# A change to a kernel

A Trainium2 kernel in raw Bass. Each change is traced through the code before it is run; then its result is given, and at the end why.

## The inputs

From the reference program:

~~~python
D_MODEL = 1024
BATCH = 1
SEQ = 256
DEPTH = 2
GRID_W = 64
ROPE_THETA = 10000.0
BLK = 128
N_BRANCH = 4
HEAD_DIM = 64
BRANCH_W = 512
LN_EPS = 1e-5
NEG_INF = -1e30
SWA_HEADS = 8
SWA_KV_HEADS = 2
SWA_WINDOW = 128
MLA_HEADS = 8
MLA_Q_RANK = 384
MLA_KV_RANK = 256
MLA_NOPE = 64
MLA_ROPE = 32
MLA_V = 64
DIFF_HEADS = 4
DIFF_QK = 64
DIFF_V = 128
NAT_HEADS = 8
NAT_KR_MAX = 8
NAT_KC = 16
PEER_HEADS = 8
PEER_NKEYS = 128
PEER_EXPERTS = PEER_NKEYS * PEER_NKEYS
PEER_DKEY = 256
PEER_TOPK = 16
PEER_TOK_BLK = 128
DN_ALPHA = (2 * DEPTH) ** 0.25
DN_BETA = (8 * DEPTH) ** -0.25
IN_WIDTHS = (
    SWA_HEADS * HEAD_DIM, SWA_KV_HEADS * HEAD_DIM, SWA_KV_HEADS * HEAD_DIM,
    MLA_Q_RANK, MLA_KV_RANK, MLA_ROPE,
    DIFF_HEADS * 2 * DIFF_QK, DIFF_HEADS * 2 * DIFF_QK, DIFF_HEADS * DIFF_V,
    NAT_HEADS * HEAD_DIM, NAT_HEADS * HEAD_DIM, NAT_HEADS * HEAD_DIM,
)
IN_SPLITS = tuple(int(v) for v in np.cumsum(IN_WIDTHS)[:-1])
D_IN = int(sum(IN_WIDTHS))
D_FF = 2816
def setup_inputs(seed=0):
    out = dict(first_inputs(seed))
    for name, value in second_inputs(seed + 1).items():
        if name != "x":
            out[name + "_2"] = value
    return out
def setup_inputs(seed=0):
    import zlib
    import numpy as np
    out = dict(_drawn_inputs(seed))
    spreads = {}
    factors = {'ada_b': 4.914,
     'swa_sink': 8.0,
     'mla_q_norm': 8.0,
     'mla_q_up': 7.953,
     'mla_kv_norm': 8.0,
     'mla_kv_up': 3.57,
     'diff_lambda_q1': 8.0,
     'diff_lambda_k1': 8.0,
     'diff_lambda_q2': 8.0,
     'diff_lambda_k2': 8.0,
     'diff_subln': 8.0,
     'nat_rpb': 8.0,
     'w_gate': 2.84,
     'ada_b_2': 3.763,
     'norm_mix_2': 8.0,
     'norm_ffn_2': 6.911,
     'gdn_norm_2': 8.0,
     'pool_scale_2': 2.851,
     'att_q_norm_2': 8.0,
     'att_k_norm_2': 8.0,
     'ffn_conv_b_2': 24.926}
    for name, (base, spread) in spreads.items():
        noise = np.random.default_rng([zlib.crc32(name.encode()), seed]).standard_normal(out[name].shape)
        drawn = base * np.exp(spread * noise) if base else spread * noise
        out[name] = jnp.asarray(drawn.astype(out[name].dtype))
    for name, factor in factors.items():
        out[name] = (out[name] * factor).astype(out[name].dtype)
    return out
~~~

## The kernel

This version passes the check below. Parts that the changes do not touch are left out, as marked.

~~~python
import itertools
import math
from contextlib import ExitStack, contextmanager
import concourse.bass as bass
from concourse import mybir
F32 = mybir.dt.float32
U32 = mybir.dt.uint32
FR = mybir.dt.float32r
ACT = mybir.ActivationFunctionType
ALU = mybir.AluOpType
AX = mybir.AxisListType
REDUCE = bass.bass_isa.ReduceOp
P = 128
D = 1024
T = 256
# ... lines 16 to 22 left out
QA, KA, VA, CQ, CKV, KR, QC, KC, VC, QD, KDN, VD, D_IN = (
# ... lines 24 to 32 left out
    def __init__(self, engine, sem, base=0):
        self.engine, self.sem, self.base, self.n = engine, sem, base, 0
# ... lines 35 to 38 left out
class Stage:
    def __init__(self, nc, name, stack):
        self.nc, self.name, self.stack, self.sems = nc, name, stack, []
    def sb(self, name, shape, dt=F32):
        return self.stack.enter_context(self.nc.sbuf_tensor(f"{self.name}_{name}", shape, dt))
    def ps(self, name, shape, dt=F32):
        return self.stack.enter_context(self.nc.psum_tensor(f"{self.name}_{name}", shape, dt))
# ... lines 46 to 66 left out
class Ahead:
    def __init__(self, nc, stack, name, shapes, slots, sources=None, tiles=None, side="left"):
        self.sources = sources
        def tile(n, shape):
            return stack.enter_context(nc.sbuf_tensor(f"{name}_{n}", shape, F32, side=side))
# ... lines 72 to 105 left out
    K = 4
# ... lines 107 to 133 left out
        self.begun = s.sem("mod_begun")
# ... lines 135 to 174 left out
class TurnedNorm:
# ... lines 176 to 185 left out
        self.scale = s.sb("norm_scale", [P, KD])
# ... lines 187 to 198 left out
    def turn_rows(self, pe):
        pe.wait_ge(self.row_in, 16)
        pe.transpose(self.ps[:, 0, 0, 0:2 * KD], self.rows[:], self.g.ident[0:2 * KD, 0:2 * KD]).then_inc(self.row_turned, 1)
# ... lines 202 to 237 left out
    def first_rows(self, act):
        act.wait_ge(self.rstd_done, 1)
        act.activation(self.u[:, 0], self.x[:, 0], ACT.Identity, bias=0.0 if self.rms else self.minus[:],
                       scale=self.rstd[:, 0]).then_inc(self.u_done[0], 1)
# ... lines 242 to 258 left out
    def half_on_act(self, act, b, h):
        act.wait_ge(self.turned, 2 * b + h + 1)
        act.wait_ge(self.cols_done, 1)
        for k in range(4 * h, 4 * h + 4):
            ins = act.activation(self.uT[:, k, b * P:(b + 1) * P], self.ps[:, b, k], ACT.Identity, bias=self.cols[:, k:k + 1],
                                 scale=self.scale[:, k:k + 1])
# ... lines 265 to 275 left out
def first_norm(nc, name, g, consts, c_all, x_in, ada_w, ada_b, x, uP, memory, ahead):
    WIDE, HK, UNITS = 512, KD // 2, 2 * D // 512
    ON_VECTOR, ON_TENSOR = (0, 1), (2, 3)
    with stage(nc, name) as s:
# ... lines 280 to 297 left out
        with nc.Block() as block:
# ... lines 299 to 314 left out
            def _(pe):
# ... lines 316 to 336 left out
                pe.transpose(ps_c[:, 2 * KD:4 * KD], bias[:], g.ident[0:2 * KD, 0:2 * KD]).then_inc(bias_turned, 1)
# ... lines 338 to 350 left out
            def _(act):
                act.dma_start(g.ident[:], consts[0]).then_inc(ident_in, 16)
# ... lines 353 to 359 left out
                for j in range(2):
                    act.wait_ge(row_summed, j + 1)
                    act.activation(row[:, j], ps_r[0:1, j], ACT.Copy).then_inc(row_done, 1)
# ... lines 363 to 402 left out
def turn_in(pe, ps, src, chunks, ident, ready, turned, first=0):
    bank = first
# ... lines 405 to 412 left out
    bank = first
# ... lines 414 to 435 left out
class EndHead:
# ... lines 437 to 472 left out
    def last_root(self, act):
        act.wait_ge(self.spread_done, 1)
        act.activation(self.sd[:, 1, 0:1], self.var[:, 1, 0:1], ACT.Sqrt, bias=self.eps[:, 0:1], scale=1.0 / D).then_inc(self.root_done[0], 1)
# ... lines 476 to 483 left out
    def spread(self, act, b, j):
# ... lines 485 to 488 left out
        act.activation(self.sd[:, b, j:j + 1], self.var[:, b, j:j + 1], ACT.Sqrt, bias=self.eps[:, j:j + 1],
                       scale=1.0 / D).then_inc(self.root_done[j], 1)
# ... lines 491 to 508 left out
    def rows(self, act, b):
        act.wait_ge(self.factors_done, b + 1)
        act.activation(self.r[:, b], self.x[:, b], ACT.Identity, bias=0.0 if self.rms else self.shift[:, b:b + 1],
                       scale=self.rstd[:, b, 1:2]).then_inc(self.norm.u_done[b], 2)
# ... lines 513 to 517 left out
def project_and_prepare(nc, name, g, xP, pre, partsP, proj, scratch, join, qsw, q_gain, kv_gain, q_up, kv_up, mq, mkv, kcat, rope64, rope32):
# ... lines 519 to 524 left out
    with stage(nc, name) as s:
# ... lines 526 to 550 left out
        with nc.Block() as block:
            @block.sync
            def _(sync):
# ... lines 554 to 556 left out
                for q in range(pre.slots, CHUNKS * HALVES):
# ... lines 558 to 565 left out
                    if q == 7:
                        sync.dma_start(proj[:, :, q_at:kv_at], rows_first(q_up)[:, 0:TB]).then_inc(up_in[0], 16)
                        sync.dma_start(q_last[:], rows_first(q_up)[:, TB]).then_inc(up_in[0], 16)
                    if q == 9:
                        sync.dma_start(proj[:, :, kv_at:], rows_first(kv_up)).then_inc(up_in[1], 16)
# ... lines 571 to 623 left out
            def _(act):
                def copy_out(n):
                    act.wait_ge(pieces.used, n * HALVES + (HALVES + 2))
                    act.activation(proj[:, :, IN_AT[n] + FRESH[n].start:IN_AT[n] + NW], ps[:, n % 2, :, FRESH[n]], ACT.Copy).then_inc(copied, 1)
                def ups_out(b):
                    for bank, (dst, width) in enumerate(((mq, QW), (mq, QW), (mkv, KVW), (mkv, KVW))):
                        h = bank % 2
                        act.wait_ge(mm_done, 4 * b + bank + 1)
                        act.activation(dst[:, b, h * width:(h + 1) * width], ps_h[:, bank, 0:width], ACT.Copy).then_inc(up_done, 1)
# ... lines 633 to 776 left out
def attend(nc, name, g, proj, qsw, mq, mkv, kcat, out, masks, nat_rows, sink_row, lams_rows, lam_init, subln_row, outP, then_load):
# ... lines 778 to 812 left out
    with stage(nc, name) as s:
# ... lines 814 to 824 left out
        qkT = s.sb("qkT", [P, 2, 2, 2 * T])
# ... lines 826 to 836 left out
        ps_t = s.ps("ps_t", [P, 512])
        ps_s = s.ps("ps_s", [P, 2, 4, T])
        ps_p = s.ps("ps_p", [P, 4 * 2 * P])
        ps_o = s.ps("ps_o", [P, 4, P])
# ... lines 841 to 844 left out
        turned, qkT_done, qk_done = s.sem("turned"), s.sem("qkT_done"), s.sem("qk_done")
# ... lines 846 to 854 left out
        with nc.Block() as block:
# ... lines 856 to 872 left out
            def _(pe):
                def turn(i, j):
                    kind, h = STEPS[i]
                    rows = MLA_QK if kind == "mla" else P
                    if j < blocks(kind):
                        n = turned_before[i] + j
                        if n >= 1:
                            pe.wait_ge(qkT_done, n)
# ... lines 881 to 885 left out
                def scores(i):
                    kind, h = STEPS[i]
                    pe.wait_ge(qkT_done, turned_before[i + 1])
# ... lines 889 to 911 left out
                def weigh(i):
# ... lines 913 to 918 left out
                    for t in range(4):
                        for kb in range(TB):
                            mm = pe.matmul(ps_o[:, t, 0:dv], pT[:, i % 2, (2 * t + kb) * P:(2 * t + kb + 1) * P],
                                           values(kind, h, t // 2, kb), start=kb == 0, stop=kb == TB - 1)
                    mm.then_inc(pv_done, 1)
                def late_turn(i):
# ... lines 925 to 933 left out
                    for c in range(4):
                        mm = pe.transpose(ps_p[:, c * P:(c + 1) * P], out[:, b, at + c * P:at + (c + 1) * P], g.ident[:])
# ... lines 936 to 951 left out
                for b in range(TB):
                    for c in range(4):
                        mm = pe.transpose(ps_s[:, b, :, :].rearrange("p a b -> p (a b)")[:, c * P:(c + 1) * P],
                                          out[:, b, at + c * P:at + (c + 1) * P], g.ident[:])
                    mm.then_inc(final_turned, 1)
            @block.scalar
            def _(act):
                def turn_copy(i):
# ... lines 960 to 963 left out
                    for j in range(blocks(kind)):
                        act.wait_ge(turned, turned_before[i] + j + 1)
                        if kind == "nat":
                            act.activation(qkT[0:rows, i % 2, j, 0:T], ps_t[0:rows, 0:T], ACT.Copy, scale=scale_of(kind))
                            act.activation(qkT[0:rows, i % 2, j, T:], ps_t[0:rows, T:], ACT.Copy).then_inc(qkT_done, 1)
                        else:
                            act.activation(qkT[0:rows, i % 2, j], ps_t[0:rows], ACT.Copy).then_inc(qkT_done, 1)
                def exps(i):
# ... lines 972 to 975 left out
                    for t in range(4):
# ... lines 977 to 982 left out
                        else:
                            ins = act.activation(prob[:, i % 2, t, 0:T], ps_s[:, i % 2, t], ACT.Exp,
                                                 bias=nmax[:, i % 2, t:t + 1], scale=scale_of(kind),
                                                 accum_out=total[:, i % 4, t:t + 1])
                    ins.then_inc(exp_done, 1)
                def probs_copy(i):
# ... lines 989 to 991 left out
                    act.activation(pT[:, i % 2, HALF:], ps_p[:, HALF:], ACT.Copy).then_inc(pT_act_done, 1)
                def late_out(i):
# ... lines 994 to 996 left out
                    outP.write_hi(act, (slice(None), slice(c0, c0 + 4), slice(b * P, (b + 1) * P)),
                                  ps_p[:, 0:HALF].rearrange("p (c t) -> p c t", t=P)).then_inc(late_hi, 1)
# ... lines 999 to 1019 left out
            def _(dve):
# ... lines 1021 to 1026 left out
                def lambdas():
                    dve.wait_ge(row_in, 16 * 6)
                    for j in range(2):
                        link(dve.tensor_tensor_reduce(out=lprod[:], in0=lvec[:, 2 * j], in1=lvec[:, 2 * j + 1], scale=1.0,
# ... lines 1031 to 1037 left out
                def maxima(i):
# ... lines 1039 to 1042 left out
                    if kind in MASKED:
# ... lines 1044 to 1048 left out
                        for t in range(4):
# ... lines 1050 to 1053 left out
                            ins = dve.tensor_tensor_reduce(out=logit[:, i % 2, t, 0:T], in0=ps_s[:, i % 2, t], in1=m,
                                                           scale=scale_of(kind) if kind == "swa" else 1.0,
# ... lines 1056 to 1062 left out
                def probs_copy(i):
# ... lines 1064 to 1066 left out
                    dve.tensor_copy(pT[:, i % 2, 0:HALF], ps_p[:, 0:HALF]).then_inc(pT_done, 1)
                def finish(i):
# ... lines 1069 to 1071 left out
                    if kind == "diff":
                        link(dve.tensor_tensor(dtmp[:], ps_o[:], rtot[:, i % 2].unsqueeze(2).to_broadcast([P, 4, P]), ALU.mult))
# ... lines 1074 to 1076 left out
                    else:
                        for hh in range(2):
                            at = BR[kind] + head_of(kind, h, hh) * 64
                            ins = dve.tensor_tensor(out[:, :, at:at + 64], ps_o[:, 2 * hh:2 * hh + 2, 0:64],
# ... lines 1081 to 1098 left out
                def late_out(i):
# ... lines 1100 to 1102 left out
                    outP.write_lo(dve, (slice(None), slice(c0, c0 + 4), slice(b * P, (b + 1) * P)),
                                  ps_p[:, 0:HALF].rearrange("p (c t) -> p c t", t=P)).then_inc(late_free, 1)
# ... lines 1105 to 1150 left out
        self.begun = s.sem("mod_begun")
# ... lines 1152 to 1189 left out
def merge_and_project(nc, name, g, uP, oP, pre, merged, mod, out_w, x, gate_row, ln_rows, row, uT, ahead, memory):
# ... lines 1191 to 1194 left out
    with stage(nc, name) as s:
# ... lines 1196 to 1213 left out
        with nc.Block() as block:
# ... lines 1215 to 1238 left out
            def _(pe):
                def turn_half(h):
                    for b in range(TB):
                        for c in range(4):
                            at = (4 * h + c) * P
                            mm = pe.transpose(ps_b[:, h, b, c * P:(c + 1) * P], merged[:, b, at:at + P], g.ident[:])
# ... lines 1245 to 1286 left out
                stay_awake(pe, ps_g[:, 0, 0, 0:T], g.ident[:], x[:, 0, 0:T], 13)
                norm.turn(pe, 1)
                stay_awake(pe, ps_g[:, 0, 0, 0:T], g.ident[:], x[:, 0, 0:T], 2)
# ... lines 1290 to 1434 left out
class Begun:
# ... lines 1436 to 1445 left out
    def turn(self, pe, b, bank):
        for c in range(4):
            at = (self.chunks.start + c) * P
            mm = pe.transpose(bank[:, c * P:(c + 1) * P], self.src[:, b, at:at + P], self.g.ident[:])
# ... lines 1450 to 1463 left out
    def weights_low(self, dve, n, k):
        q = self.order[n]
        dve.wait_ge(self.w_hi, n * Pieces.K + k + 1)
        dve.wait_ge(self.pre.loaded[q], 16)
        at = (slice(None), slice(k, k + 1))
        self.parts[n].write_lo(dve, at, self.pre.tiles[q][0][at]).then_inc(self.w_split, 1)
# ... lines 1470 to 1477 left out
def turn_project_norm(nc, name, g, begun, x, gate_row, row, gain_cols, uP, uT, ahead):
    NW, LATE = 512, 1 - begun.early
    src, srcP, pre, y = begun.src, begun.srcP, begun.pre, begun.y
    with stage(nc, name) as s:
# ... lines 1482 to 1486 left out
        ps_t = s.ps("ps_t", [P, TB, 2, 4 * P])
        res = GatedSum(s, x, y, gate_row)
        norm = TurnedNorm(s, g, x, row, gain_cols, uP, uT, res.t, ps_t[:])
        turned, src_hi, src_done = s.sem("turned"), s.sem("src_hi"), s.sem("src_done")
        link_v, y_done = s.sem("link_v"), s.sem("y_done")
        with nc.Block() as block:
# ... lines 1493 to 1499 left out
            def _(pe):
                for b in range(TB):
                    for c in range(4):
                        at = (4 * LATE + c) * P
                        mm = pe.transpose(ps_t[:, b, 0, c * P:(c + 1) * P], src[:, b, at:at + P], g.ident[:])
# ... lines 1505 to 1521 left out
                stay_awake(pe, y[:, 0, 0:T], g.ident[:], x[:, 0, 0:T], 6)
                norm.turn(pe, 1)
                stay_awake(pe, y[:, 0, 0:T], g.ident[:], x[:, 0, 0:T], 2)
            @block.scalar
            def _(act):
                def src_half(b):
                    act.wait_ge(turned, b + 1)
                    srcP.write_hi(act, (slice(None), slice(4 * LATE, 4 * LATE + 4), slice(b * P, (b + 1) * P)),
                                  ps_t[:, b, 0].rearrange("p (c t) -> p c t", c=4)).then_inc(src_hi, 1)
# ... lines 1531 to 1547 left out
            def _(dve):
                link = Chain(dve, link_v)
                def src_half(b):
                    dve.wait_ge(src_hi, b + 1)
                    srcP.write_lo(dve, (slice(None), slice(4 * LATE, 4 * LATE + 4), slice(b * P, (b + 1) * P)),
                                  ps_t[:, b, 0].rearrange("p (c t) -> p c t", c=4)).then_inc(src_done, 1)
# ... lines 1554 to 1577 left out
def choose_and_gate(nc, name, g, uT, uP, pre, keys, slotT, us, kept, table, room, then_load):
    H, K = PEER_H, TOPK
# ... lines 1580 to 1586 left out
    with stage(nc, name) as s:
# ... lines 1588 to 1626 left out
        with nc.Block() as block:
# ... lines 1628 to 1640 left out
            def _(pe):
# ... lines 1642 to 1667 left out
                def turn_slots(b):
                    pe.wait_ge(slots_done, b + 1)
                    for j in range(3):
                        mm = pe.transpose(ps[:, b, j * P:(j + 1) * P], slots[:, b, j], g.ident[:])
# ... lines 1672 to 1696 left out
            def _(act):
                def scores_out(n):
# ... lines 1699 to 1701 left out
                    act.activation(scores[:, n % 2], ps_s[:, n % 2, 0:TB * NKEYS].rearrange("p (b n) -> p b n", b=TB),
                                   ACT.Copy).then_inc(sc_done, 1)
# ... lines 1704 to 1706 left out
                def distances(b, j):
                    act.wait_ge(apart, 2 * b + j + 1)
                    act.activation(hit[:, j], hit[:, j], ACT.Abs, scale=256.0).then_inc(apart_abs, 1)
                def slots_out(b):
                    act.wait_ge(turned, b + 1)
                    act.activation(slotT[:, :, b * P:(b + 1) * P], ps[:, b, 0:3 * P].rearrange("p (c t) -> p c t", c=3),
                                   ACT.Copy).then_inc(slots_kept, 1)
# ... lines 1714 to 1716 left out
                def hot(n):
# ... lines 1718 to 1726 left out
                    act.activation(row[:, u, 0:ON_ACT], away[:, u], ACT.Relu, bias=1.0, scale=-1.0).then_inc(act_hot_done, 1)
                def gates_out(n):
                    act.wait_ge(gates_done, n + 1)
                    act.activation(table[:, :, n * GRP:(n + 1) * GRP], ps_g[:, n % 2].rearrange("p (t i) -> p i t", t=GRP),
                                   ACT.Copy).then_inc(gates_kept, 1)
                for at in u_halves:
                    uP.write_hi(act, at, uT[at]).then_inc(uP_hi, 1)
                for n in range(PEER_G):
# ... lines 1735 to 1737 left out
                    act.activation(qT[:, n % 2], ps_q[:, n % 2, 0:T], ACT.Copy).then_inc(qT_done, 1)
# ... lines 1739 to 1832 left out
def experts(nc, name, uP, table, kept, sources, pre_v, y, silu, ada, mods, spread, gate_row, gain_row):
# ... lines 1834 to 1839 left out
    with stage(nc, name) as s:
# ... lines 1841 to 1880 left out
        with nc.Block() as block:
# ... lines 1882 to 1951 left out
            def _(act):
# ... lines 1953 to 1957 left out
                def early(n):
                    act.wait_ge(pre_v.loaded[n % RING], (n // RING + 1) * 16)
                    for c in range(2):
                        act.wait_ge(v_used, 2 + v_users(n, c))
                        act.activation(v_part(n, c)[0], pre_v.tiles[n % RING][0][:, c * 512:(c + 1) * 512], ACT.Copy).then_inc(v_hi, 1)
# ... lines 1963 to 2037 left out
GDN_H, GDN_D = 4, 128
# ... lines 2039 to 2051 left out
def delta_inputs(nc, name, g, hT, uP, pre, pre_z, small, pool, zw, zp, qkT, vT, rates, spread, out, join, ahead):
# ... lines 2053 to 2055 left out
    with stage(nc, name) as s:
# ... lines 2057 to 2082 left out
        with nc.Block() as block:
# ... lines 2084 to 2097 left out
            def _(pe):
# ... lines 2099 to 2141 left out
                stay_awake(pe, ps_nz[:, 3, 0:T], g.ident[:], head.gate[:, 0:T], 6)
                head.norm.turn(pe, 0)
                stay_awake(pe, ps_nz[:, 3, 0:T], g.ident[:], head.gate[:, 0:T], 3)
# ... lines 2145 to 2153 left out
                for b in range(TB):
                    mm = pe.transpose(ps_ba[:, BA_T + b * 8:BA_T + (b + 1) * 8], ba8[:, b * P:(b + 1) * P],
                                      g.ident[0:2 * GDN_H, 0:2 * GDN_H])
# ... lines 2157 to 2174 left out
                for gr in range(4):
                    for b in range(TB):
                        mm = pe.matmul(ps_n[:, gr], zp[:, b, 512 + gr * P:512 + (gr + 1) * P], pool["pk"][:, b, gr],
# ... lines 2178 to 2181 left out
                for b in range(TB):
                    for gr in range(4):
                        mm = pe.matmul(ps_z[:, b, gr * P:(gr + 1) * P], pooled[:, gr, b * P:(b + 1) * P], pool["pw"][:, gr],
# ... lines 2185 to 2187 left out
            def _(act):
                link = Chain(act, link_a)
                def raw_out(n):
# ... lines 2191 to 2193 left out
                    act.activation(raw[:, n % 2, PAD:], ps_x[:, n % 2, 0:T], ACT.Copy).then_inc(raw_done, 1)
# ... lines 2195 to 2218 left out
                act.activation(ba8[:], ps_ba[0:2 * GDN_H, 0:T], ACT.Copy).then_inc(ba_kept, 1)
# ... lines 2220 to 2222 left out
                link(act.activation(ba[:], ps_ba[:, BA_T:BA_T + 16].rearrange("p (b h) -> p b h", b=TB), ACT.Copy))
# ... lines 2224 to 2228 left out
                link(act.activation(absa[:], absa[:], ACT.Exp, scale=-1.0))
# ... lines 2230 to 2250 left out
                act.activation(zp[:, :, 512:], ps_z[:], ACT.Copy).then_inc(zpool_kept, 1)
                act.wait_ge(pk_done, 1)
                act.activation(pooled[:], ps_n[:], ACT.Copy).then_inc(pooled_done, 1)
                act.wait_ge(z_done, 4)
                act.activation(zp[:, :, 0:512], ps_x[:], ACT.Copy)
            @block.vector
            def _(dve):
# ... lines 2258 to 2325 left out
                dve.scalar_tensor_tensor(out=qkT[:, 0:4], in0=sq[:, 0:4], scalar=float(GDN_D) ** -0.5, in1=conv[:, 0:4],
# ... lines 2327 to 2332 left out
                dve.tensor_tensor(qkT[:, 4:8], sq[:, 4:8], conv[:, 4:8], ALU.mult)
# ... lines 2334 to 2336 left out
def delta_rule(nc, name, g, qkT, vT, rates, spread, rows, zp, out, begun):
    NQ, LEVELS, HQ = NPROB, 7, NPROB // 2
    with stage(nc, name) as s:
# ... lines 2340 to 2375 left out
        with nc.Block() as block:
# ... lines 2377 to 2381 left out
            def _(pe):
# ... lines 2383 to 2388 left out
                for p, c, h in probs:
                    mm = pe.matmul(pD[:, p], spread[:, 0, p], g.ident[:], start=True, stop=True)
                mm.then_inc(tD, 1)
                for p, c, h in probs:
                    k = qkT[:, 4 + h, c * P:(c + 1) * P]
                    mm = pe.matmul(pA[:, p], k, k, start=True, stop=True)
                mm.then_inc(tA, 1)
                for p, c, h in probs:
                    mm = pe.transpose(pB[:, p], vT[:, h, c * P:(c + 1) * P], g.ident[:])
                mm.then_inc(tB, 1)
                pe.wait_ge(fD, 1)
                for p, c, h in probs:
                    mm = pe.transpose(pD[:, p], qkT[:, 4 + h, c * P:(c + 1) * P], g.ident[:])
                mm.then_inc(tD, 1)
                pe.wait_ge(fC, 3)
                for h in range(2):
                    pe.wait_ge(LT_done, h + 1)
                    for p in half_of(h):
                        mm = pe.transpose(pC[:, p], LT[:, p], g.ident[:])
# ... lines 2408 to 2411 left out
                def turn_inverse(j, h):
# ... lines 2413 to 2415 left out
                    for p in half_of(h):
                        mm = pe.transpose(pC[:, p], XT[:, p], g.ident[:])
                    mm.then_inc(tC, 1)
                for j in range(1, LEVELS):
# ... lines 2420 to 2440 left out
                    if last:
                        for p, c, h in probs:
                            mm = pe.matmul(pC[:, p], qkT[:, 4 + h, c * P:(c + 1) * P], qkT[:, h, c * P:(c + 1) * P], start=True, stop=True)
# ... lines 2444 to 2476 left out
            def _(gps):
                gps.wait_ge(L_done, 1)
                gps.wait_ge(masked, 1)
                gps.wait_ge(X_done, 2)
                gps.wait_ge(XT_done, 2)
                for j in range(2, LEVELS):
                    if j >= 3:
                        gps.wait_ge(tB, level_tB(j - 2, 1))
                    gps.tensor_tensor(C[:, j % 2], L[:], all_of(mask[:, 1 + LEVELS + j], NQ), ALU.mult).then_inc(masked, 1)
                gps.wait_ge(z_done, 1)
                gps.tensor_tensor(zs[:], zs[:], all_of(gain[:], NQ), ALU.mult).then_inc(zg_done, 1)
            @block.scalar
            def _(act):
                link = Chain(act, link_a)
                for h, at in enumerate(halves):
                    act.wait_ge(ein_done, h + 1)
                    for p in range(at.start, at.stop):
                        ins = act.activation(ET[:, p], ET[:, p], ACT.Exp, bias=rates[:, 2, p:p + 1])
                    ins.then_inc(ET_done, 1)
# ... lines 2496 to 2498 left out
                act.activation(vtok[:], pB[:], ACT.Copy).then_inc(fB, 2)
# ... lines 2500 to 2503 left out
                act.activation(ktok[:], pD[:], ACT.Copy).then_inc(fD, 1)
                act.wait_ge(tC, 3)
                act.wait_ge(X_done, 2)
                act.activation(L[:], pC[:], ACT.Copy).then_inc(L_done, 1)
# ... lines 2508 to 2511 left out
                for j in range(1, LEVELS):
                    for h, at in enumerate(halves):
                        act.wait_ge(tB, level_tB(j, h))
                        act.activation(M2[:, at], pB[:, at], ACT.Copy).then_inc(fB, 1)
                        if j >= 2:
                            act.wait_ge(tC, level_tC(j - 1, h))
                            act.activation(X[:, at], pC[:, at], ACT.Copy).then_inc(X_done, 1)
# ... lines 2519 to 2523 left out
                act.activation(wT[:], pB[:, GDN_H:], ACT.Copy).then_inc(w_done, 1)
                act.wait_ge(tC, level_tC(LEVELS - 2, 1) + 2)
                act.activation(S1[:], pC[:, 0:GDN_H], ACT.Copy).then_inc(S_done, 1)
# ... lines 2527 to 2532 left out
            def _(dve):
# ... lines 2534 to 2552 left out
                dve.tensor_tensor(XT[:], all_of(g.ident[:], NQ), CT[:], ALU.subtract).then_inc(XT_done, 2)
                dve.wait_ge(tC, 3)
                dve.tensor_tensor(C[:, 1], pC[:], all_of(mask[:, 2 + LEVELS], NQ), ALU.mult).then_inc(masked, 1)
                link(dve.tensor_tensor(C[:, 0], pC[:], all_of(mask[:, 1 + LEVELS], NQ), ALU.mult))
                dve.tensor_tensor(X[:], all_of(g.ident[:], NQ), C[:, 0], ALU.subtract).then_inc(X_done, 2)
                for j in range(1, LEVELS):
                    for h, at in enumerate(halves):
                        dve.wait_ge(tD, level_tD(j, h))
                        dve.wait_ge(XT_done, 2 * (j - 1) + (h + 1))
                        dve.tensor_tensor(XT[:, at], XT[:, at], pD[:, at], ALU.subtract).then_inc(XT_done, 1)
                        if j in (2, 3):
                            begun.weights_low(dve, 0, 2 * (j - 2) + h)
                        if j == 4:
                            begun.low(dve, h, banks[h])
                        if j == 5:
                            begun.weights_low(dve, 1, h)
                    if j == 1:
                        dve.wait_ge(eg_done, 1)
                        dve.wait_ge(fD, 2)
                        link(dve.tensor_tensor(begc[:], egc[:], rates[:, 0], ALU.mult))
                        dve.tensor_tensor(kdec[:], ktok[:, 0:GDN_H], bc(kds[:, 0:GDN_H]), ALU.mult).then_inc(sides_done, 1)
                    elif j == 2:
                        dve.wait_ge(fB, 2)
                        dve.tensor_tensor(vtok[:], vtok[:], bc(rates[:, 0]), ALU.mult).then_inc(sides_done, 1)
                    elif j == 3:
                        dve.tensor_tensor(ktok[:, GDN_H:], ktok[:, GDN_H:], bc(begc[:, GDN_H:]), ALU.mult).then_inc(sides_done, 1)
                    elif j == 4:
                        dve.wait_ge(fC, 3)
                        dve.tensor_tensor(qg[:], qg[:], qkT[:, 0:GDN_H, P:], ALU.mult).then_inc(sides_done, 1)
                dve.wait_ge(tC, level_tC(LEVELS - 2, 1) + 1)
                dve.tensor_tensor(IT[:], pC[:], ET[:], ALU.mult).then_inc(it_done, 1)
                for h, at in enumerate(halves):
                    dve.wait_ge(tA, 1 + (h + 1))
                    dve.tensor_copy(vtok[:, at], pA[:, at]).then_inc(vn_done, 1)
                for k in range(2, Pieces.K):
                    begun.weights_low(dve, 1, k)
                dve.wait_ge(tD, level_tD(LEVELS - 1, 1) + 1)
                dve.wait_ge(vn_done, 2)
                dve.tensor_tensor(vtok[:, GDN_H:], vtok[:, GDN_H:], pD[:, 0:GDN_H], ALU.subtract).then_inc(vn_done, 1)
                for h, at in enumerate(halves):
                    dve.wait_ge(o_done, h + 1)
                    dve.wait_ge(osq_done, h + 1)
                    link(dve.tensor_reduce(oss[:, at], osq[:, at], AX.X, ALU.add))
                    dve.tensor_scalar(oss[:, at], oss[:, at], 1.0 / GDN_D, RMS_EPS, ALU.mult, ALU.add).then_inc(oss_done, 1)
                dve.wait_ge(zg_done, 1)
# ... lines 2598 to 2602 left out
ATT_G, ATT_H, ATT_D = 3, 8, 128
SPAN = 3 * P
def project_qkv(nc, name, xP, pre, parts, dst, ss, squares):
    NW, HALVES = 512, 2
    CHUNKS = 3 * ATT_G * D // NW
    HEADS = NW // P
    NORMED = [n for n in range(CHUNKS) if n % 6 < 4]
    with stage(nc, name) as s:
# ... lines 2611 to 2615 left out
        with nc.Block() as block:
# ... lines 2617 to 2638 left out
            def _(act):
                def out_and_square(n):
                    act.wait_ge(pieces.used, n * HALVES + (HALVES + 2))
                    act.activation(dst[:, :, n * NW:(n + 1) * NW], ps[:, n % 2], ACT.Copy).then_inc(copied, 1)
# ... lines 2643 to 2658 left out
            def _(dve):
                link = Chain(dve, link_v)
                def add_squares(n):
                    j = NORMED.index(n)
                    gr, head = n // 6, (n % 6) * HEADS
                    dve.wait_ge(squared, j + 1)
                    dve.tensor_reduce(ss[:, :, gr, head:head + HEADS], squares[:, j % 2].rearrange("p (b h e) -> p b h e", b=TB, e=P),
                                      AX.X, ALU.add).then_inc(summed, 1)
                def norm_keys(gr):
                    for b in range(TB):
                        k = dst[:, b, (gr * 3 + 1) * D:(gr * 3 + 2) * D].rearrange("p (h e) -> p h e", e=P)
                        dve.tensor_tensor(k, k, ss[:, b, gr, ATT_H:].unsqueeze(2).to_broadcast([P, ATT_H, P]), ALU.mult)
# ... lines 2671 to 2685 left out
def dilated_attention(nc, name, g, proj, ss, q_norm, k_norm, bias_d, slope_row, out, begun):
# ... lines 2687 to 2689 left out
    with stage(nc, name) as s:
        bias0 = s.sb("bias0", [P, ATT_G, SPAN])
        bias = s.sb("bias", [P, 2, ATT_G, SPAN])
        slope = s.sb("slope", [P, ATT_H])
        gcol = s.sb("gcol", [P, 2])
        kgain = s.sb("kgain", [P, 1])
        early_room = begun.pre.tiles[begun.order[3]][0][:].rearrange("p k n -> p (k n)")
        qkT = [early_room[:, 0:ATT_G * 2 * T].rearrange("p (g t) -> p g t", g=ATT_G), s.sb("qkT", [P, ATT_G, 2 * T])]
        logit = s.sb("logit", [P, 2, ATT_G, SPAN])
        prob = s.sb("prob", [P, 2, ATT_G, SPAN])
# ... lines 2700 to 2703 left out
        turned_queries = proj[:].rearrange("p b (g n) -> p b g n", g=ATT_G)
# ... lines 2705 to 2707 left out
        ps_s, ps_t = banks[:, 0:ATT_G], banks[:, ATT_G]
        spare = [banks[:, ATT_G], banks[:, ATT_G - 1]]
        ps_p = s.ps("ps_p", [P, 12, P])
        ps_o = s.ps("ps_o", [P, 512])
        in_, col_in, link_v = s.sem("in"), s.sem("col_in"), s.sem("link_v")
        gain_done, bias_done, stt_done = s.sem("gain_done"), s.sem("bias_done"), s.sem("stt_done")
        turned, qkT_done, qk_done = s.sem("turned"), s.sem("qkT_done"), s.sem("qk_done")
        max_done, exp_done, pt_done = s.sem("max_done"), s.sem("exp_done"), s.sem("pt_done")
        pT_done, pv_done, out_done = s.sem("pT_done"), s.sem("pv_done"), s.sem("out_done")
        def qcol(gr, h):
            return (gr * 3) * D + h * P
        def kcol(gr, h):
            return (gr * 3 + 1) * D + h * P
        def vcol(gr, h):
            return (gr * 3 + 2) * D + h * P
        PAIRS = ((0, 0), (1, 0), (1, 1))
        with nc.Block() as block:
            @block.sync
            def _(sync):
                sync.dma_start(gcol[:, 0:1], q_norm.unsqueeze(1)).then_inc(col_in, 16)
                sync.dma_start(gcol[:, 1:2], k_norm.unsqueeze(1)).then_inc(col_in, 16)
                sync.dma_start(slope[:], row_of(slope_row)).then_inc(in_, 16)
                sync.dma_start(bias0[:], bias_d).then_inc(in_, 16)
                for j in range(3):
                    begun.load(sync, j)
                sync.wait_ge(qk_done, NS - 1)
                begun.load(sync, 3)
            @block.gpsimd
            def _(pool):
                pool.wait_ge(in_, 32)
                for h in range(ATT_H):
                    if h >= 2:
                        pool.wait_ge(stt_done, h - 1)
                    pool.tensor_scalar(bias[:, h % 2], bias0[:], slope[:, h:h + 1], 1.0, ALU.mult, ALU.mult).then_inc(bias_done, 1)
            @block.tensor
            def _(pe):
                def turn(i, gr):
                    n = ATT_G * i + gr
                    if n >= 1:
                        pe.wait_ge(qkT_done, n)
                    for b in range(TB):
                        pe.transpose(ps_t[:, b * P:(b + 1) * P], proj[:, b, qcol(gr, i):qcol(gr, i) + P], g.ident[:])
                        mm = pe.transpose(ps_t[:, T + b * P:T + (b + 1) * P], proj[:, b, kcol(gr, i):kcol(gr, i) + P], g.ident[:])
                    mm.then_inc(turned, 1)
                def scores(i):
                    pe.wait_ge(qkT_done, ATT_G * (i + 1))
                    if i >= 1:
                        pe.wait_ge(stt_done, i)
                    for gr in range(ATT_G):
                        pe.matmul(ps_s[:, gr, 0:P], qkT[i % 2][:, gr, 0:P], qkT[i % 2][:, gr, T:T + P], start=True, stop=True)
                        mm = pe.matmul(ps_s[:, gr, P:SPAN], qkT[i % 2][:, gr, P:T], qkT[i % 2][:, gr, T:2 * T], start=True, stop=True)
                    mm.then_inc(qk_done, 1)
                def turn_probs(i):
# ... lines 2761 to 2763 left out
                    for gr in range(ATT_G):
                        for j in range(3):
                            mm = pe.transpose(ps_p[:, 3 * gr + j], prob[:, i % 2, gr, j * P:(j + 1) * P], g.ident[:])
                    mm.then_inc(pt_done, 1)
                def weigh(i):
# ... lines 2769 to 2771 left out
                    for qb in range(TB):
                        terms = [(gr, j, kb) for gr in range(ATT_G) for j, (q, kb) in enumerate(PAIRS) if q == qb]
                        for n, (gr, j, kb) in enumerate(terms):
                            mm = pe.matmul(ps_o[:, qb * P:(qb + 1) * P], pT[i % 2][:, gr, j * P:(j + 1) * P],
                                           proj[:, kb, vcol(gr, i):vcol(gr, i) + P], start=n == 0, stop=n == len(terms) - 1)
                    mm.then_inc(pv_done, 1)
                for i in range(NS + WEIGH):
# ... lines 2779 to 2788 left out
                    if i == NS:
                        pe.wait_ge(out_done, NS // 2)
                        pe.wait_ge(qkT_done, ATT_G * NS)
# ... lines 2792 to 2802 left out
            @block.scalar
            def _(act):
                act.wait_ge(gain_done, 1)
                for i in range(NS + EXPS):
                    if i < NS:
                        if i >= 2:
                            act.wait_ge(qk_done, i - 1)
                        for gr in range(ATT_G):
                            act.wait_ge(turned, ATT_G * i + gr + 1)
                            act.activation(qkT[i % 2][:, gr, 0:T], ps_t[:, 0:T], ACT.Copy)
                            act.activation(qkT[i % 2][:, gr, T:2 * T], ps_t[:, T:2 * T], ACT.Copy, scale=kgain[:]).then_inc(qkT_done, 1)
                    if 1 <= i <= 4:
                        for k in range(2 * i - 2, 2 * i):
                            begun.weights_high(act, k // Pieces.K, k % Pieces.K)
                    if i >= EXPS:
                        n = i - EXPS
                        act.wait_ge(max_done, n + 1)
                        if n >= 2:
                            act.wait_ge(pt_done, n - 1)
# ... lines 2822 to 2828 left out
            def _(dve):
                link = Chain(dve, link_v)
                dve.wait_ge(col_in, 32)
                dve.scalar_tensor_tensor(out=kgain[:], in0=gcol[:, 0:1], scalar=SCALE, in1=gcol[:, 1:2],
                                         op0=ALU.mult, op1=ALU.mult).then_inc(gain_done, 1)
                def maxima(i):
# ... lines 2835 to 2838 left out
                    for gr in range(ATT_G):
                        for qb, (lo, hi) in enumerate(((0, P), (P, SPAN))):
                            ins = dve.scalar_tensor_tensor(out=logit[:, i % 2, gr, lo:hi], in0=ps_s[:, gr, lo:hi],
                                                           scalar=ss[:, qb, gr, i:i + 1], in1=bias[:, i % 2, gr, lo:hi],
# ... lines 2843 to 2848 left out
                for i in range(NS + WEIGH):
                    if SCORES <= i < NS + SCORES:
                        maxima(i - SCORES)
                    if PROBS <= i < NS + PROBS:
# ... lines 2853 to 2855 left out
                            dve.wait_ge(pv_done, n - 1)
                        dve.tensor_copy(pT[n % 2], ps_p[:, 0:9].rearrange("p (g j) e -> p g (j e)", g=ATT_G)).then_inc(pT_done, 1)
                    if i >= WEIGH:
                        n = i - WEIGH
                        link(dve.reciprocal(rtot[:, n % 2], total[:, n % 4]))
                        dve.wait_ge(pv_done, n + 1)
                        dve.tensor_tensor(out[:, :, n * P:(n + 1) * P], ps_o[:, 0:2 * P].rearrange("p (b e) -> p b e", b=TB),
                                          rtot[:, n % 2].unsqueeze(2).to_broadcast([P, TB, P]), ALU.mult).then_inc(out_done, 1)
                    if 2 <= i < 2 + 2 * Pieces.K:
                        begun.weights_low(dve, (i - 2) // Pieces.K, (i - 2) % Pieces.K)
                    if NS <= i < NS + TB:
                        begun.low(dve, i - NS, spare[i - NS])
FF_TILES, FF_TAPS = 22, 3
def conv_ffn(nc, name, g, hP, pre, pre_d, taps_d, bias_d, x, gate_row, following=None):
    RING, PAD = pre.slots, FF_TAPS - 1
    PEEL = 2 + RING
    ROUNDS = (FF_TILES - PEEL) // RING
    HALF = D // 2
    ALL = slice(None)
    with stage(nc, name) as s:
# ... lines 2876 to 2915 left out
        with nc.Block() as block:
# ... lines 2917 to 2937 left out
            def _(pe):
# ... lines 2939 to 2958 left out
                if norm:
                    norm.turn_rows(pe)
                    norm.turn(pe, 0)
                    stay_awake(pe, y[:, 0, 0:T], g.ident[:], x[:, 0, 0:T], 5)
                    norm.turn(pe, 1)
                    stay_awake(pe, y[:, 0, 0:T], g.ident[:], x[:, 0, 0:T], 2)
            @block.scalar
            def _(act):
# ... lines 2967 to 2986 left out
                def copy_raw(n, slot, loads):
                    act.wait_ge(up_used, n * 2 + 3)
                    act.wait_ge(cv_done, n + 1)
                    act.activation(raw[:, slot % 2, PAD:], ps_u[:, 0, slot % 2, 0:T], ACT.Copy).then_inc(raw_done, 1)
# ... lines 2991 to 3064 left out
def first_mixer(nc, g, a, l, x, uP, mod, start, ended, following):
    with ExitStack() as stack:
        with ExitStack() as middle:
# ... lines 3068 to 3073 left out
            with ExitStack() as inner:
                def tile(name, shape):
                    return inner.enter_context(nc.sbuf_tensor(f"{name}{l}", shape, F32))
                proj = tile("proj", [P, TB, D_IN])
# ... lines 3078 to 3082 left out
                with ExitStack() as first:
# ... lines 3084 to 3087 left out
                    join = start(a["mods"][l][MIX_COLS:MIX_COLS + 2 * D], scratch.rearrange("p (k t) -> p k t", k=KD), [pre.first],
                                 (proj[:].rearrange("p b n -> p (b n)"), turns[:]))
                    project_and_prepare(nc, f"in_proj{l}", g, uP, pre, outP, proj, scratch, join, qsw,
# ... lines 3091 to 3094 left out
                attend(nc, f"attend{l}", g, proj, qsw, mq, mkv, kcat, tile("branches", [P, TB, 2048]), (a["k_swa_mask"], a["k_nat_mask"]),
# ... lines 3096 to 3135 left out
def even_mixer(nc, g, a, x, uP, join, ended, gate_row, following):
    with ExitStack() as stack:
# ... lines 3138 to 3140 left out
        with ExitStack() as inner:
            def tile(name, shape):
                return inner.enter_context(nc.sbuf_tensor(name, shape, F32))
            zp = tile("z_pool", [P, TB, D])
            qkT = tile("qkT", [P, 2 * GDN_H, T])
# ... lines 3146 to 3150 left out
            with ExitStack() as early:
# ... lines 3152 to 3160 left out
                delta_inputs(nc, "delta_in", g, uT, uP, qkv, pre, small, pool, parts, zp, qkT, vT, rates, spread, out, join(uT), [rows.first])
                ended()
            begun = Begun(g, out, uP, out_w, parts, stack.enter_context(nc.psum_tensor("even_y", [P, TB, D], F32)), 1)
            delta_rule(nc, "delta", g, qkT, vT, rates, spread, rows, zp, out, begun)
        turn_project_norm(nc, "even_proj", g, begun, x, gate_row, *following())
def odd_mixer(nc, g, a, x, uP, pre, ring, gate_row, following):
    with ExitStack() as stack:
# ... lines 3168 to 3170 left out
        with ExitStack() as inner:
            proj = inner.enter_context(nc.sbuf_tensor("qkv", [P, TB, 3 * ATT_G * D], F32))
            ss = inner.enter_context(nc.sbuf_tensor("qk_norm", [P, TB, ATT_G, 2 * ATT_H], F32))
            project_qkv(nc, "qkv_proj", uP, pre, parts, proj, ss, out)
            ring.close()
            begun = Begun(g, out, uP, out_w, parts, stack.enter_context(nc.psum_tensor("odd_y", [P, TB, D], F32)), 0)
            dilated_attention(nc, "dilated", g, proj, ss, a["att_q_norm_2"][0], a["att_k_norm_2"][0], a["k_dil"],
                              a["k_slope"], out, begun)
        turn_project_norm(nc, "odd_proj", g, begun, x, gate_row, *following())
def two_blocks(nc, a, out):
# ... lines 3181 to 3183 left out
    with ExitStack() as stack:
        def sb(name, shape):
            return stack.enter_context(nc.sbuf_tensor(name, shape, F32))
        g.ident = sb("ident", [P, P])
# ... lines 3188 to 3331 left out
~~~

## The check

Each version is built for the chip and then run in the instruction-level simulator with its race detector on. The run must end, and the outputs must be finite and agree with the reference within bounds. A version can fail by a data race, a semaphore race, a deadlock, NaN or inf, wrong values, a read of memory that it has not written, or a refusal by the build. The simulator fills memory that was never written with NaN and refuses most reads of bytes that still belong to an earlier tile.

## Change 1, to the kernel above

~~~diff
--- before.py
+++ after.py
@@ -2720,6 +2720,7 @@
             return (gr * 3 + 1) * D + h * P
         def vcol(gr, h):
             return (gr * 3 + 2) * D + h * P
+        turn_at = [(ps_t[:, 0:T], ps_t[:, T:2 * T]), (ps_o[:, T:2 * T], ps_p[:, 9:11].rearrange("p c t -> p (c t)"))]
         PAIRS = ((0, 0), (1, 0), (1, 1))
         with nc.Block() as block:
             @block.sync
@@ -2743,11 +2744,12 @@
             def _(pe):
                 def turn(i, gr):
                     n = ATT_G * i + gr
-                    if n >= 1:
-                        pe.wait_ge(qkT_done, n)
+                    to_q, to_k = turn_at[n % 2]
+                    if n >= 2:
+                        pe.wait_ge(qkT_done, n - 1)
                     for b in range(TB):
-                        pe.transpose(ps_t[:, b * P:(b + 1) * P], proj[:, b, qcol(gr, i):qcol(gr, i) + P], g.ident[:])
-                        mm = pe.transpose(ps_t[:, T + b * P:T + (b + 1) * P], proj[:, b, kcol(gr, i):kcol(gr, i) + P], g.ident[:])
+                        pe.transpose(to_q[:, b * P:(b + 1) * P], proj[:, b, qcol(gr, i):qcol(gr, i) + P], g.ident[:])
+                        mm = pe.transpose(to_k[:, b * P:(b + 1) * P], proj[:, b, kcol(gr, i):kcol(gr, i) + P], g.ident[:])
                     mm.then_inc(turned, 1)
                 def scores(i):
                     pe.wait_ge(qkT_done, ATT_G * (i + 1))
@@ -2808,9 +2810,10 @@
                         if i >= 2:
                             act.wait_ge(qk_done, i - 1)
                         for gr in range(ATT_G):
+                            from_q, from_k = turn_at[(ATT_G * i + gr) % 2]
                             act.wait_ge(turned, ATT_G * i + gr + 1)
-                            act.activation(qkT[i % 2][:, gr, 0:T], ps_t[:, 0:T], ACT.Copy)
-                            act.activation(qkT[i % 2][:, gr, T:2 * T], ps_t[:, T:2 * T], ACT.Copy, scale=kgain[:]).then_inc(qkT_done, 1)
+                            act.activation(qkT[i % 2][:, gr, 0:T], from_q, ACT.Copy)
+                            act.activation(qkT[i % 2][:, gr, T:2 * T], from_k, ACT.Copy, scale=kgain[:]).then_inc(qkT_done, 1)
                     if 1 <= i <= 4:
                         for k in range(2 * i - 2, 2 * i):
                             begun.weights_high(act, k // Pieces.K, k % Pieces.K)
~~~

### Trace

**Step 1. The diff, hunk by hunk.**
- Hunk 1 adds `turn_at`. Entry 0 is `ps_t[:, 0:T]` and `ps_t[:, T:2 * T]`. Entry 1 is `ps_o[:, T:2 * T]` and `ps_p[:, 9:11]` flattened.
- Hunk 2, PE `turn`: picks entry `n % 2`, with n = 3i + gr. The wait moves from `qkT_done >= n` (n >= 1) to `qkT_done >= n - 1` (n >= 2), and the transposes write `to_q` and `to_k`.
- Hunk 3, ACT: picks the same entry by `(ATT_G * i + gr) % 2` and copies from it into `qkT`. The waits on `turned` and the increments of `qkT_done` are unchanged.

**Step 2. Shapes, bounds and legality of the new operands.**
- `ps_o` is `[P, 512]` fp32, 2048 bytes, one bank. Columns 256:512 are bytes 1024 to 2047, so 256 columns are in bounds.
- `ps_p` is `[P, 12, P]` fp32, 6144 bytes, three banks. Blocks 0-3 are in its first bank, 4-7 in its second and 8-11 in its third.
- Blocks 9 and 10 are bytes 4608 to 5631, contiguous, and flatten to 256 columns.
- Each transpose writes 128 fp32 columns inside one bank. ACT may read PSUM, and the copies are 256 to 256 columns. Nothing here is illegal or too large, and no memory is added.

**Step 3. Do the two sides agree on the parity, and is every byte written before it is read?**
- i=0: n = 0, 1, 2 use entries 0, 1, 0. i=1: n = 3, 4, 5 use 1, 0, 1. i=2: n = 6, 7, 8 use 0, 1, 0.
- ACT computes the same n.
- Both `b` iterations fill columns 0:128 and 128:256 of each half before `mm.then_inc(turned, 1)`. ACT waits `turned >= n + 1`.
- So no NaN-filled byte is read, and the values reach the same `qkT` columns.

**Step 4. Is a turn buffer overwritten before ACT has read it?**
- n=2 rewrites entry 0 and waits `qkT_done >= 1`, which is the copy of turn 0. n=3 waits for 2, the copy of turn 1. A late one, n=23, waits for 22, the copy of turn 21, which used the same entry.
- The increment sits on the second copy of a pair. ACT is a strict FIFO, and the pair's first copy precedes it.
- The same-address reuse is ordered.

**Step 5. Deadlock or semaphore race?**
- The new wait asks for one less than the old one, so PE only runs further ahead.
- `turned` is raised by PE alone and `qkT_done` by ACT alone, both cumulative.
- `scores(i)` still waits `ATT_G * (i + 1)`, and `qkT[i % 2]` is still protected by `qk_done >= i - 1`. No cycle and no ambiguous count appears.

**Step 6. Does a transpose break an open accumulation in `ps_o`?**
- `weigh` accumulates with `start=n == 0` into columns 0:256 of that bank. A transpose clears written bits over the bank, which would damage a group left open.
- `weigh` contains the whole `terms` loop for each `qb`, so no `turn` falls inside a group. PE matmuls complete in order.
- The sums survive. A later `start` clears bits and leaves the data of the upper half.

**Step 7. Who else touches the bank of `ps_o`?**
- DVE reads it: `dve.tensor_tensor(out[:, :, n * P:(n + 1) * P], ps_o[:, 0:2 * P]...)`, after `pv_done >= n + 1`, and then raises `out_done`.
- PE's `turn` now writes columns 256:512 of the same bank on odd n. Its only wait is `qkT_done`, with no `out_done` in it.
- The Trainium skill's PSUM page says that a TensorE write and a VectorE read of one bank and quadrant at the same time raise PSUM_COLLISION, even on disjoint columns, and that guarding must be by bank and not by address. All 128 partitions are used, so every quadrant is shared.

**Step 8. Does something indirect order them?**
- The loop is `for i in range(NS + WEIGH)`. Turns go up to i = NS - 1, while weighs begin after a lag, so for a stretch each PE trip holds three turns and one weigh. The PE lines that fix the order in a trip (2779-2788) and the constants are left out.
- After `weigh(n)` raises `pv_done`, PE goes on to later turns. Every trip has an odd turn: the middle one for even i, the first and third for odd i.
- For such a turn to be safe, `qkT_done >= 3i + gr - 1` must imply DVE's output n. ACT reaches those copies after its exps of the previous trip, which wait `max_done`.
- DVE's trip runs `maxima`, then the `pT` copy, then the output. So a met `max_done` proves at most the outputs of earlier DVE trips, not the output belonging to the weigh just issued.
- `qk_done` comes from PE itself and adds nothing about DVE.
- On the printed lines, the DVE read and the next odd transpose into that bank are unordered.

**Step 9. The third bank of `ps_p`.**
- `turn_probs` writes blocks 0 to 8, and DVE reads `ps_p[:, 0:9]` into `pT`. Block 8 shares its bank with blocks 9 and 10.
- PE now writes blocks 9 and 10 in a turn, and ACT reads them. The DVE copy of block 8 runs after `pt_done`, and neither the turn nor the ACT copy waits on `pT_done` in the printed lines.
- PE may therefore write the bank during DVE's read. ACT may read it during DVE's read too, and the page counts two readers from different engines as a collision as well.
- Before the change, ACT took turns only from `ps_t`, whose bank DVE does not read while turns are running.

**Step 10. ACT against PE in those banks.**
- ACT's copy of an odd turn reads `ps_o` and `ps_p`. `weigh` and `turn_probs` write lower columns of those same banks. Their wait lines (2761-2763, 2769-2771) are left out, so whether an earlier `scores` wait covers this pair cannot be shown.
- This is a further possible conflict. It is not needed for the finding.

**Step 11. The tail.**
- At `i == NS` PE waits `qkT_done` for all 24 turns before the spare banks are used. `spare` holds `banks[:, 3]` and `banks[:, 2]`, neither of them a new turn buffer. Nothing is added there.

**Step 12. Weighing.**
- Addresses, parity, values and counts hold. What fails is bank sharing: the second turn buffer lies in banks that DVE reads on its own schedule, and `turn` waits on ACT only.
- Two independent pairs show it, `ps_o` in step 7 and `ps_p` block 8 in step 9.
- The left-out PE lines could hide an ordering wait, but one placed for same-address reuse would hardly fall before every odd turn.
- The forecast is a PSUM bank conflict reported as a race, before any value could differ.

Verdict before the run: it fails with a data race (chance of passing: 8 in 100).

### Result

The version failed with a data race.

~~~text
PsumBankConflict: PSUM bank conflict (core 0): PE WRITE(dilated_ps_p) and the earlier Activation READ(dilated_ps_p) both use PSUM bank 6, partitions 0-31, and nothing orders them: the earlier instruction is Activation instruction #3175 and engine PE is only synchronized with Activation instructions through #3173.
Prior Instruction I-25631 : ACT Activation out=[dt.float32@dilated_qkT_set+256:[[1536, 128], [1, 256]]] in=[dt.float32@dilated_ps_p_set+1152:[[1536, 128], [1, 256]], 0, dt.float32@dilated_kgain_set:[[1, 128], [1, 1]], 0] func=ActivationFunctionType.Copy  update:S[dilated_qkT_done]++1
Current Instruction I-25277 :  PE Matmult out=[dt.float32@dilated_ps_p_set+1024:[[1536, 128], [1, 128]]] in=[dt.float32@ident_set:[[128, 128], [1, 128]], dt.float32@dilated_prob_set+1024:[[2304, 128], [1, 128]]] start_tensor_calc=True stop_tensor_calc=True is_transpose=True tile_size=(128, 128) tile_position=(0, 0)  update:S[dilated_pt_done]++1
~~~

## Why change 1 failed

Another version passed the same check. Against the failing version (the hunks that bear on the fault; 4 others are left out):

~~~diff
--- before.py
+++ after.py
@@ -2720,7 +2717,6 @@
             return (gr * 3 + 1) * D + h * P
         def vcol(gr, h):
             return (gr * 3 + 2) * D + h * P
-        turn_at = [(ps_t[:, 0:T], ps_t[:, T:2 * T]), (ps_o[:, T:2 * T], ps_p[:, 9:11].rearrange("p c t -> p (c t)"))]
         PAIRS = ((0, 0), (1, 0), (1, 1))
         with nc.Block() as block:
             @block.sync
@@ -2740,16 +2736,18 @@
                     if h >= 2:
                         pool.wait_ge(stt_done, h - 1)
                     pool.tensor_scalar(bias[:, h % 2], bias0[:], slope[:, h:h + 1], 1.0, ALU.mult, ALU.mult).then_inc(bias_done, 1)
+                    if h >= 4:
+                        for k in range(2 * h - 8, 2 * h - 6):
+                            begun.weights_low(pool, k // Pieces.K, k % Pieces.K)
             @block.tensor
             def _(pe):
                 def turn(i, gr):
                     n = ATT_G * i + gr
-                    to_q, to_k = turn_at[n % 2]
-                    if n >= 2:
-                        pe.wait_ge(qkT_done, n - 1)
+                    if n >= 1:
+                        pe.wait_ge(qkT_done, n)
                     for b in range(TB):
-                        pe.transpose(to_q[:, b * P:(b + 1) * P], proj[:, b, qcol(gr, i):qcol(gr, i) + P], g.ident[:])
-                        mm = pe.transpose(to_k[:, b * P:(b + 1) * P], proj[:, b, kcol(gr, i):kcol(gr, i) + P], g.ident[:])
+                        pe.transpose(ps_t[:, b * P:(b + 1) * P], proj[:, b, qcol(gr, i):qcol(gr, i) + P], g.ident[:])
+                        mm = pe.transpose(ps_t[:, T + b * P:T + (b + 1) * P], proj[:, b, kcol(gr, i):kcol(gr, i) + P], g.ident[:])
                     mm.then_inc(turned, 1)
                 def scores(i):
                     pe.wait_ge(qkT_done, ATT_G * (i + 1))
@@ -2810,10 +2808,9 @@
                         if i >= 2:
                             act.wait_ge(qk_done, i - 1)
                         for gr in range(ATT_G):
-                            from_q, from_k = turn_at[(ATT_G * i + gr) % 2]
                             act.wait_ge(turned, ATT_G * i + gr + 1)
-                            act.activation(qkT[i % 2][:, gr, 0:T], from_q, ACT.Copy)
-                            act.activation(qkT[i % 2][:, gr, T:2 * T], from_k, ACT.Copy, scale=kgain[:]).then_inc(qkT_done, 1)
+                            act.activation(qkT[i % 2][:, gr, 0:T], ps_t[:, 0:T], ACT.Copy)
+                            act.activation(qkT[i % 2][:, gr, T:2 * T], ps_t[:, T:2 * T], ACT.Copy, scale=kgain[:]).then_inc(qkT_done, 1)
                     if 1 <= i <= 4:
                         for k in range(2 * i - 2, 2 * i):
                             begun.weights_high(act, k // Pieces.K, k % Pieces.K)
~~~

The second turn buffer put the keys of odd turns in `ps_p[:, 9:11]`. Block 8 of `ps_p`, the last one that `turn_probs` writes, starts at element 1024. Blocks 9 and 10 start at 1152. All three lie in the third 512-element bank, which the message calls bank 6.

The message names the pair: ACT #3175 reads from 1152 into `qkT` with `kgain`, and a PE transpose from `prob` writes block 8. PE is synchronized with ACT only through #3173. `turn` now waits `qkT_done >= n - 1`, so turn n proves copies only through turn n - 2. The copy's output, `dilated_qkT` from element 256, is the key half of group 0 in `qkT[1]`, so it belongs to the first turn of an odd trip, and it lies two ACT instructions past the last proven one. The wait of that trip's third turn would prove this copy, so this `turn_probs` runs before that turn. The waits left out of `turn_probs` evidently do not cover it.

In the passing kernel ACT copies turns only from `ps_t`, in another bank, and `turn` waits `qkT_done >= n`. The repair deletes `turn_at` and restores both, which cures the conflict.

The deciding rule is on the Trainium skill's PSUM page: engines must be kept apart by bank and quadrant, not by address. A TensorE write overlapping a ScalarE read there raises an error, and the reader mostly gets wrong data, so a chip is exposed too when the two overlap in time.

The trace in hindsight. The trace reached bank sharing, but led with other pairs: DVE reads in steps 7 to 9. The reported pair, ACT's odd-turn copy against `turn_probs`, stands only in step 10, as "a further possible conflict". The result settles that doubt for `ps_p`; the `ps_o` half and both DVE pairs are not run.

Step 8 rested on the left-out trip order and constants, step 10 on the left-out waits. The "late one, n=23" in step 4 and "all 24 turns" in step 11 assume NS is 8, which is not printed. Step 12's remark about a hidden wait was a guess. The passing version has neither DVE pair on odd turns, since turns go only to `ps_t`.

To carry over. When a second buffer is placed in unused columns of PSUM tensors, list every engine that touches those whole banks, and check each pair for an order. A wait loosened for double buffering may no longer prove the last copy done.
